# A change to a kernel

A Trainium2 kernel in Tile. Each change is traced through the code before it is run; then its result is given, and at the end why.

## The inputs

From the reference program:

~~~python
D_MODEL = 2048
BATCH = 1
SEQ = 256
DEPTH = 1
DA_HEADS = 4
DA_HD = 64
DA_W = DA_HEADS * 2 * DA_HD
SW_HEADS = 8
SW_KV = 2
SW_HD = 64
WINDOW = 128
SW_QW = SW_HEADS * SW_HD
SW_KW = SW_KV * SW_HD
MB_HEADS = 8
MB_HD = 64
MB_W = MB_HEADS * MB_HD
MB_BLOCK = 256
MB_TOPK = 3
MB_CHUNK = 32
Q_BLOCK = 128
N_BUCKETS = 32
MAX_DIST = 128
N_ATT_HEADS = DA_HEADS + SW_HEADS + MB_HEADS
N_BRANCH = 3
IN_W = 3 * DA_W + SW_QW + 2 * SW_KW + 3 * MB_W + N_BRANCH * D_MODEL
D_FF = 5632
CONV_W = 3
EPS = 1e-6
DEPTH_2 = 2
N_MIXERS = 2
GRID_W = 64
N_META = 16
NORM_EPS = 1e-6
ATTN_HEADS = 16
ATTN_KV_HEADS = 8
ATTN_GROUP = ATTN_HEADS // ATTN_KV_HEADS
ATTN_HEAD_DIM = 128
ATTN_WIDTH = ATTN_HEADS * ATTN_HEAD_DIM
ATTN_KV_WIDTH = ATTN_KV_HEADS * ATTN_HEAD_DIM
ATTN_IN = 2 * ATTN_WIDTH + 2 * ATTN_KV_WIDTH
ROPE_THETA = 10000.0
ROPE_AXIS_DIM = ATTN_HEAD_DIM // 2
GLA_HEADS = 4
GLA_KEY_DIM = D_MODEL // 2
GLA_VALUE_DIM = D_MODEL
GLA_HEAD_K = GLA_KEY_DIM // GLA_HEADS
def setup_inputs(seed=0):
    out = dict(first_inputs(seed))
    for name, value in second_inputs(seed + 1).items():
        if name != "x":
            out[name + "_2"] = value
    return out
def setup_inputs(seed=0):
    import zlib
    import numpy as np
    out = dict(_drawn_inputs(seed))
    spreads = {}
    factors = {'sinks': 4.641,
     'post_ffn_g': 3.465,
     'post_norm_2': 3.469,
     'attn_q_norm_2': 8.0,
     'attn_k_norm_2': 8.0,
     'gla_gk_bias_2': 2.671,
     'gla_o_norm_2': 6.124}
    for name, (base, spread) in spreads.items():
        noise = np.random.default_rng([zlib.crc32(name.encode()), seed]).standard_normal(out[name].shape)
        drawn = base * np.exp(spread * noise) if base else spread * noise
        out[name] = __import__('jax').numpy.asarray(drawn.astype(out[name].dtype))
    for name, factor in factors.items():
        out[name] = (out[name] * factor).astype(out[name].dtype)
    return out
~~~

## The kernel

This version passes the check below. Parts that the changes do not touch are left out, as marked.

~~~python
import math
from contextlib import ExitStack
import numpy as np
import concourse.bass as bass
import concourse.tile as tile
from concourse import mybir
F32 = mybir.dt.float32
F32R = mybir.dt.float32r
AF = mybir.ActivationFunctionType
ALU = mybir.AluOpType
AX = mybir.AxisListType
PSUM = bass.MemoryType.PSUM
DRAM = bass.MemoryType.DRAM
P = 128
D = 2048
S = 256
NM = 16
T2 = S + NM
DFF = 5632
EPS = 1e-6
NEG = -1e30
NT1 = [(0, 128), (128, 128)]
NT2 = [(0, 128), (128, 128), (256, 16)]
_COLS = [
    ("pre_mix_g", 16), ("post_mix_g", 16), ("pre_ffn_g", 16), ("post_ffn_g", 16),
    ("pre_norm0", 16), ("post_norm0", 16), ("pre_norm1", 16), ("post_norm1", 16),
    ("b_gate", 48), ("conv_w0", 88), ("conv_w1", 88), ("conv_w2", 88), ("conv_b", 88),
    ("subln", 1), ("q_norm", 1), ("q_norm_s", 1), ("k_norm", 1), ("k_norm_s", 1), ("o_norm", 4), ("neg_up", 1), ("late", 1),
]
COL = {}
_n = 0
for _name, _w in _COLS:
    COL[_name] = _n
    _n += _w
NCOL = _n
class Net:
    def __init__(self, tc, ctx, d, out):
        self.tc, self.nc, self.d, self.out = tc, tc.nc, d, out
        self.const = ctx.enter_context(tc.tile_pool(name="const", bufs=1))
        self.wp = ctx.enter_context(tc.tile_pool(name="wp", bufs=1))
        self.gp = ctx.enter_context(tc.tile_pool(name="gp", bufs=1))
        self.sm = ctx.enter_context(tc.tile_pool(name="sm", bufs=1))
        self.dr = ctx.enter_context(tc.tile_pool(name="dr", bufs=1, space=DRAM))
        self.alt = 0
        self.held, self.hold = 0, (None, None)
        self.floor = 0
        self.pre = {}
        self.later, self.wait = [], 0
    def grp(self, T, name, dt=F32, n=4):
        return self.gp.tile([P, n, T], dt, tag="g", bufs=NG, name=name)
    def early(self, *tiles):
        for t in tiles:
            self.nc.gpsimd.memset(t[0:1, 0, 0:1].bitcast(F32), 0.0)
    def mm(self, name):
        return self.ps.tile([P, 512], F32, tag="mm", bufs=MMB, name=name)
    def ms(self, name):
        return self.ps.tile([P, 512], F32, tag="ms", bufs=8 - MMB, name=name)
    def small(self, shape, name, bufs=2, dt=F32):
        return self.sm.tile(shape, dt, tag=name, bufs=bufs, name=name)
    def temp(self, shape, name, bufs=2, dt=F32, tag=None):
        return self.tmp.tile(shape, dt, tag=tag or name, bufs=bufs, name=name)
    def col(self, name, i=0):
        c = COL[name] + i
        return self.cols[:, c:c + 1]
    def colb(self, name, i, n, T):
        c = COL[name] + i
        return self.cols[:, c:c + n, None].to_broadcast([P, n, T])
    def copy(self, out, in_):
        self.alt ^= 1
        if self.alt:
            self.nc.scalar.activation(out, in_, AF.Copy)
        else:
            self.nc.vector.tensor_copy(out, in_)
    def wquad(self, w, g, q, ncols=512, kc=4):
        with self.tc.high_priority(offset=max(0, min(PRI, self.tc.cur_priority - self.floor))):
            return self.wquad_(w, g, q, ncols, kc)
    def wquad_(self, w, g, q, ncols, kc):
        nc = self.nc
        parts = []
        for j in range(0, kc, 2):
            raw = self.wp.tile([P, 2, 512], F32, tag="raw", bufs=RAWB, name="raw")
            load = nc.sync.dma_start(raw[:, :, :ncols], w[g, q, :, j * ncols:(j + 2) * ncols].rearrange("p (k c) -> p k c", c=ncols))
            if self.later and self.wait <= 0:
                to, x = self.later.pop(0)
                self.after(nc.sync.dma_start(to, x), load)
            self.wait -= 1
            wh = self.wp.tile([P, 2, 512], F32R, tag="wh", bufs=HLB, name="wh")
            wl = self.wp.tile([P, 2, 512], F32R, tag="wl", bufs=HLB, name="wl")
            r = raw[:, :, :ncols]
            a = nc.scalar.activation(wh[:, :, :ncols], r, AF.Copy)
            v = nc.vector.tensor_sub(wl[:, :, :ncols], r, wh[:, :, :ncols].bitcast(F32))
            if self.held:
                self.held -= 1
                self.after(a, self.hold[0])
                self.after(v, self.hold[1])
            for i in range(2):
                parts.append((wh[:, i, :ncols], wl[:, i, :ncols]))
        return parts
    def load_half(self, w, g, q, j, queue):
        raw = self.gp.tile([P, 2, 512], F32, tag="g", bufs=NG, name="rawa")
        queue.dma_start(raw, w[g, q, :, j * 512:j * 512 + 1024].rearrange("p (k c) -> p k c", c=512))
        return raw
    def split_half(self, raw):
        wh = self.gp.tile([P, 2, 512], F32R, tag="g", bufs=NG, name="wha")
        wl = self.gp.tile([P, 2, 512], F32R, tag="g", bufs=NG, name="wla")
        self.nc.scalar.activation(wh, raw, AF.Copy)
        self.nc.vector.tensor_sub(wl, raw, wh.bitcast(F32))
        return [(wh[:, i], wl[:, i]) for i in range(2)]
    def ahead(self, w, g, n):
        raws = [self.load_half(w, g, q, j, self.nc.gpsimd) for q in range(n) for j in (0, 2)]
        parts = [self.split_half(r) for r in raws]
        self.pre[id(w), g] = [parts[2 * q] + parts[2 * q + 1] for q in range(n)]
    def first(self, w, xs, ah, al, gname, n):
        nc, d = self.nc, self.d
        raws = []
        for g in range(4):
            for j in (0, 2):
                if g == 0:
                    nc.sync.dma_start(xs[g][:, j:j + 2, :], d["x"][:, 4 * g + j:4 * g + j + 2, :])
                elif j == 0:
                    nc.sync.dma_start(xs[g], d["x"][:, 4 * g:4 * g + 4, :])
                if g < n:
                    raws.append(self.load_half(w, 0, g, j, nc.sync))
        self.floor = self.tc.cur_priority
        parts = []
        for g in range(4):
            if g < n:
                parts.append(self.split_half(raws[2 * g]))
            self.split(xs[g], gname, 4 * g, ah[g], al[g], S)
            if g < n:
                parts.append(self.split_half(raws[2 * g + 1]))
        self.pre[id(w), 0] = [parts[2 * q] + parts[2 * q + 1] for q in range(n)]
    def after(self, i, prev):
        if prev is not None:
            self.tc.add_manual_dep(i.ins, prev.ins.name, mybir.DependencyInfo(
                mybir.DependencyClass.NoSync, mybir.DependencyReason.DATA), reason="order")
        return i
    def gemm(self, w, g, KQ, ah, al, T, ncols=512, t0=0, name="mm", kc=4, tail=False):
        nc = self.nc
        nch = (ncols + P - 1) // P
        per = 2 if T == S else 1
        tiles = [self.mm(f"{name}{i}") for i in range((nch + per - 1) // per)]
        pre = self.pre.pop((id(w), g), [])
        for q in range(KQ):
            parts = pre[q] if q < len(pre) else self.wquad(w, g, q, ncols, kc)
            js, cs = range(kc), range(nch)
            order = [(p, j, c) for j in js for c in cs for p in (0, 2, 1)]
            if ORD and q < len(pre):
                order = [(p, j, c) for j in js for pp in ((0, 1), (2,)) for c in cs for p in pp]
            if tail and q == KQ - 1:
                order = [(p, j, c) for c in cs for j in js for p in (0, 2, 1)]
            for p, j, c in order:
                wh, wl = parts[j]
                a = (al if p == 2 else ah)[q][:, j, t0:t0 + T]
                m = min(P, ncols - c * P)
                o = tiles[c // per][:m, (c % per) * T:(c % per) * T + T]
                first = q == 0 and j == 0 and p == 0 and c % per == 0
                last = q == KQ - 1 and j == kc - 1 and p == 1 and (c % per == per - 1 or c == nch - 1)
                nc.tensor.matmul(o, (wl if p == 1 else wh)[:, c * P:c * P + m], a, start=first, stop=last, skip_group_check=True)
        out = []
        for i, t in enumerate(tiles):
            n = min(per, nch - i * per)
            out.append((t[:, :n * T].rearrange("p (c t) -> p c t", t=T), i * per, n))
        return out
    def gemm_tok(self, w, g, KQ, ah, al, name="mt"):
        nc = self.nc
        tiles = [self.mm(f"{name}{i}") for i in range(2)]
        for q in range(KQ):
            for j, (wh, wl) in enumerate(self.wquad(w, g, q)):
                first, last = (q == 0 and j == 0), (q == KQ - 1 and j == 3)
                for t in range(2):
                    h, l = ah[q][:, j, t * P:t * P + P], al[q][:, j, t * P:t * P + P]
                    nc.tensor.matmul(tiles[t], h, wh, start=first, stop=False)
                    nc.tensor.matmul(tiles[t], l, wh, start=False, stop=False)
                    nc.tensor.matmul(tiles[t], h, wl, start=False, stop=last)
        return tiles
    def rcols(self, sq, toks, inv_d, name="rc"):
        return self.rcols_n([sq], toks, inv_d, name)
    def colsum(self, pc, sq, toks, first, last, i=0):
        n = len(toks)
        for j, (t0, m) in enumerate(toks):
            self.nc.tensor.matmul(pc[:m, i * n + j:i * n + j + 1], sq[:, t0:t0 + m], self.ones[:, 0:1],
                                  start=first and i == 0 and j == 0, stop=last, skip_group_check=True)
    def rcols_n(self, sqs, toks, inv_d, name):
        pc = self.ms("pc")
        for i, sq in enumerate(sqs):
            self.colsum(pc, sq, toks, True, True, i)
        return self.rpow(pc, len(sqs), toks, inv_d, name)[0]
    def rcols_t(self, xs, toks, inv_d, name):
        nc = self.nc
        n, k = len(toks), len(xs)
        ss = self.small([P, 16], name + "s")
        for j, (t0, m) in enumerate(toks):
            pt = self.ms("ptn")
            for i, x in enumerate(xs):
                nc.tensor.transpose(pt[:m, i * P:(i + 1) * P], x[:, t0:t0 + m], self.ident)
            junk = self.small([P, 4 * P], "junk", bufs=1)
            for i in range(k):
                nc.scalar.activation(junk[:m, i * P:(i + 1) * P], pt[:m, i * P:(i + 1) * P], AF.Square,
                                     accum_out=ss[:m, i * n + j:i * n + j + 1])
        return self.rpow(ss, k, toks, inv_d, name)[0]
    def rpow(self, pc, k, toks, inv_d, name):
        nc = self.nc
        n = len(toks)
        c = self.small([P, 16], name + "c")
        full = n if toks[-1][1] == P else n - 1
        if full < n:
            nc.vector.memset(c[:, :n * k], 1.0)
        pv = pc[:, :n * k].rearrange("p (i j) -> p i j", j=n)
        cv = c[:, :n * k].rearrange("p (i j) -> p i j", j=n)
        v = nc.vector.tensor_scalar(cv[:, :, :full], pv[:, :, :full], inv_d, EPS, op0=ALU.mult, op1=ALU.add)
        if full < n:
            m = toks[-1][1]
            nc.vector.tensor_scalar(cv[:m, :, full:], pv[:m, :, full:], inv_d, EPS, op0=ALU.mult, op1=ALU.add)
        r = self.small([P, 16], name)
        nc.gpsimd.tensor_tensor(r[:, :n * k], c[:, :n * k], self.mhalf[:, :n * k], op=ALU.pow)
        return r, v
    def bcast(self, r, i0, toks, out):
        for j, (t0, m) in enumerate(toks):
            self.nc.tensor.transpose(out[:, t0:t0 + m], r[:m, i0 + j:i0 + j + 1].to_broadcast([m, P]), self.ident[:m, :m])
    def rrow(self, sq, T, inv_d, name):
        toks = NT1 if T == S else NT2
        r = self.rcols(sq, toks, inv_d)
        pb = self.ms("pb")
        self.bcast(r, 0, toks, pb)
        R = self.small([P, T2], name, bufs=1)
        self.nc.vector.tensor_copy(R[:, :T], pb[:, :T])
        return R[:, :T], r
    def split(self, x, gname, gi, hi, lo, T, n=4):
        nc = self.nc
        for i in range(n):
            g = self.col(gname, gi + i)
            nc.scalar.activation(hi[:, i, :], x[:, i, :], AF.Copy, scale=g)
            nc.vector.scalar_tensor_tensor(lo[:, i, :], x[:, i, :], g, hi[:, i, :].bitcast(F32), op0=ALU.mult, op1=ALU.subtract)
    def sumsq(self, acc, x, T, first, n=4):
        nc = self.nc
        sq = self.grp(T, "sq")
        nc.scalar.activation(sq[:, :n, :T], x, AF.Square)
        eng = nc.vector if SQV else nc.gpsimd
        for i in range(n):
            if first and i == 1:
                eng.tensor_add(acc, sq[:, 0, :T], sq[:, 1, :T])
            elif not first or i:
                eng.tensor_add(acc, acc, sq[:, i, :T])
    def out_norm(self, w, KQ, yh, yl, T, gname, name, nxt=None):
        nc = self.nc
        toks = NT1 if T == S else NT2
        acc = self.small([P, T2], "acc", bufs=2)[:, :T]
        zs = []
        for g in range(4):
            z = self.grp(T, f"{name}z{g}")
            zs.append(z)
            if nxt and g == nxt[3]:
                self.ahead(*nxt[:3])
            tiles = self.gemm(w, g, KQ, yh, yl, T, name=name, tail=g == 3)
            for pv, c0, n in tiles:
                sq = self.small([P, 2, T2], "sqz", bufs=2)
                for i in range(n):
                    c = c0 + i
                    gain = self.col(gname, g * 4 + c)
                    nc.scalar.activation(sq[:, i, :T], pv[:, i, :], AF.Square)
                    if g == 3 and c == 3:
                        stat = self.ms("stat")
                        self.colsum(stat, acc, toks, True, False)
                        self.colsum(stat, sq[:, i, :T], toks, False, True)
                        r, _ = self.rpow(stat, 1, toks, 1.0 / D, "rc")
                        pb = self.ms("pb")
                        self.bcast(r, 0, toks, pb)
                    elif g == 0 and c == 0:
                        nc.vector.tensor_copy(acc, sq[:, 0, :T])
                    else:
                        nc.vector.tensor_add(acc, acc, sq[:, i, :T])
                    nc.vector.tensor_scalar(z[:, c, :], pv[:, i, :], gain, None, op0=ALU.mult)
        self.floor = self.tc.cur_priority
        return zs, pb
    def resid(self, zs, pb, xs, T, gname, name):
        nc = self.nc
        T1 = xs[0].shape[2]
        toks = NT1 if T1 == S else NT2
        R = self.small([P, T2], "Rz", bufs=1)[:, :T]
        nc.scalar.activation(R, pb[:, :T], AF.Copy)
        chain = {}
        def keep(eng, i):
            chain[eng] = self.after(i, chain.get(eng))
# ... lines 285 to 287 left out
        def mul(c):
            g, k = divmod(c, 4)
            zz, x = zs[g][:, k, :T], xs[g][:, k, :T]
            keep("v", nc.vector.tensor_mul(zz, zz, pb[:, :T] if c < 2 else R))
            if c < POOLC:
                keep("v", nc.vector.tensor_add(x, x, zz))
            else:
                keep("p", nc.gpsimd.tensor_add(x, x, zz))
        def high(c):
            g, k = divmod(c, 4)
            keep("a", nc.scalar.activation(hs[g][:, k, :], xs[g][:, k, :], AF.Copy, scale=self.col(gname, c)))
            if c == 3:
                acc = self.grp(T1, "acc4")
                sqs.append(acc)
            if k == 3:
                sq = sqs[0] if g == 0 else self.grp(T1, "sq")
                keep("a", nc.scalar.activation(sq, xs[g], AF.Square))
                if g:
                    sqs.append(sq)
        def low(c):
            g, k = divmod(c, 4)
            keep("v", nc.vector.scalar_tensor_tensor(ls[g][:, k, :], xs[g][:, k, :], self.col(gname, c), hs[g][:, k, :].bitcast(F32),
                                                     op0=ALU.mult, op1=ALU.subtract))
# ... lines 311 to 329 left out
        R = self.small([P, T2], "Rn", bufs=1)
# ... lines 331 to 333 left out
    def evac(self, out, pv, R, n, T, scale=None):
        Rb = R[:, None, :T].to_broadcast([P, n, T])
        if scale is None:
            self.nc.vector.tensor_mul(out, pv, Rb)
        else:
            self.nc.vector.scalar_tensor_tensor(out, pv, scale, Rb, op0=ALU.mult, op1=ALU.mult)
    def project(self, w, gi, ah, al, R, T, name, first=False):
        t = self.grp(T, name)
        for pv, c0, n in self.gemm(w, gi, 4, ah, al, T, name=name):
            if first:
                self.nc.scalar.activation(t[:, c0:c0 + n, :], pv, AF.Copy)
            else:
                self.evac(t[:, c0:c0 + n, :], pv, R, n, T)
        if first:
            self.evac(t, t, R, 4, T)
        return t
    def consts(self):
        nc, d = self.nc, self.d
        self.cols = self.const.tile([P, NCOL], F32, name="cols")
        nc.scalar.dma_start(self.cols[:, :16], d["cols"][:, :16])
        nc.gpsimd.dma_start(self.cols[:, 16:], d["cols"][:, 16:])
        self.ident = self.const.tile([P, P], F32, name="ident")
        nc.gpsimd.dma_start(self.ident, d["ident"])
        self.ones = self.const.tile([P, 1], F32, name="ones")
        nc.vector.memset(self.ones, 1.0)
        self.mhalf = self.const.tile([P, 16], F32, name="mhalf")
        nc.vector.memset(self.mhalf, -0.5)
    def bias_rows(self):
        nc, d = self.nc, self.d
        W = 384
        tab = self.gp.tile([32, 20], F32, tag="g", bufs=NG, name="tab")
        oh = self.gp.tile([32, W], F32, tag="g", bufs=NG, name="oh")
        mk = self.gp.tile([20, W], F32, tag="g", bufs=NG, name="mk")
# ... lines 367 to 372 left out
        rows = self.dr.tile([20, W], F32, name="rows")
        nc.gpsimd.dma_start(rows, mk)
        skew = self.dr.tile([20, P * (W + 1)], F32, name="skew")
# ... lines 376 to 378 left out
    def bias_tile(self, h0):
        W = 384
        t = self.grp(S, f"bias{h0}")
        sk = self.skew[h0:h0 + 4, :P * W].rearrange("h (p w) -> p h w", w=W)[:, :, P - 1:P - 1 + S]
        self.nc.gpsimd.dma_start(t, sk)
        return t
    def softmax4(self, maps, sinks=None):
        nc = self.nc
        E = self.temp([P, 4, 384], "E", bufs=2)
        mx = self.temp([P, 8], "mx", bufs=2)
        sums = self.temp([P, 8], "sums", bufs=2)
        for i, (q, k, b) in enumerate(maps):
# ... lines 391 to 395 left out
            nc.vector.tensor_tensor_reduce(out=E[:, i, 256:384], in0=sp[:, 256:384], in1=b[:, 128:256], scale=1.0, scalar=-3e38,
                                           op0=ALU.add, op1=ALU.max, accum_out=mx[:, 2 * i + 1:2 * i + 2])
        if sinks is not None:
            sk = sinks[:, :, None].to_broadcast([P, 4, 2])
            mv = mx.rearrange("p (h t) -> p h t", t=2)
# ... lines 401 to 406 left out
        for i in range(4):
            for t, sl in ((0, slice(0, 256)), (1, slice(256, 384))):
                c = 2 * i + t
                nc.scalar.activation(E[:, i, sl], E[:, i, sl], AF.Exp, bias=nm[:, c:c + 1], accum_out=sums[:, c:c + 1])
        if sinks is not None:
            nc.vector.tensor_add(sums, sums, es)
        ri = self.temp([P, 8], "ri", bufs=2)
        nc.vector.reciprocal(ri, sums)
        return E, ri
    def scaled(self, E, ri, i):
        for t, sl in ((0, slice(0, 256)), (1, slice(256, 384))):
            c = 2 * i + t
            self.nc.vector.tensor_scalar(E[:, i, sl], E[:, i, sl], ri[:, c:c + 1], None, op0=ALU.mult)
    def pv(self, pr, v, out):
        nc = self.nc
        pt = self.ms("pt")
        nc.tensor.transpose(pt[:, 0:128], pr[:, 256:384], self.ident)
        nc.tensor.transpose(pt[:, 128:256], pr[:, 0:128], self.ident)
        nc.tensor.transpose(pt[:, 256:384], pr[:, 128:256], self.ident)
        pts = self.temp([P, 384], "pts", bufs=2)
        self.copy(pts, pt[:, :384])
        nc.tensor.matmul(out[:, 0:256], v[:, 0, :], pts[:, 0:256], start=True, stop=False)
        nc.tensor.matmul(out[:, 128:256], v[:, 1, :], pts[:, 256:384], start=False, stop=True)
    def to_parts(self, x, name, T=S):
        hi, lo = self.grp(T, name + "h", F32R), self.grp(T, name + "l", F32R)
        return hi, lo
    def put_parts(self, x, hi, lo):
        self.nc.scalar.activation(hi, x, AF.Copy)
        self.nc.vector.tensor_sub(lo, x, hi.bitcast(F32))
    def block1_mix(self):
# ... lines 437 to 440 left out
        al = [self.grp(S, f"al{g}", F32R) for g in range(4)]
        self.first(w_in, xs, ah, al, "pre_mix_g", START)
        acc = self.small([P, T2], "acc", bufs=2)
        for g in range(4):
# ... lines 445 to 464 left out
        def proj(gi, name, scale=None, ncols=512):
            t = self.grp(S, name)
            for pv, c0, n in self.gemm(w_in, gi, 4, ah, al, S, name=name) if ncols == 512 else \
                    self.gemm(d["w_in_b"], 0, 4, ah, al, S, ncols=ncols, name=name):
                self.evac(t[:, c0:c0 + n, :], pv, R, n, S, scale)
            return t
        def proj_tok(gi, name):
            v = self.gp.tile([P, 2, 512], F32, tag="g", bufs=NG, name=name)
            for t, pt in enumerate(self.gemm_tok(w_in, gi, 4, ah, al, name)):
                nc.vector.tensor_scalar(v[:, t, :], pt, rc[:, t:t + 1], None, op0=ALU.mult)
            return v
# ... lines 476 to 504 left out
        def pair_attention(q, kf, vf, h0s, sinks, name):
# ... lines 506 to 508 left out
            for u, h0 in enumerate(h0s):
                bias = self.bias_tile(h0)
                maps = [(q[64 * (i % 2):64 * (i % 2) + 64, 2 * u + i // 2, :], kf(u, i), bias[:, i, :]) for i in range(4)]
                E, ri = self.softmax4(maps, None if sinks is None else sinks[:, 4 * u:4 * u + 4])
                for i in range(4):
                    if i % 2 == 0:
# ... lines 515 to 523 left out
        vb = self.gp.tile([P, 2, P], F32, tag="g", bufs=NG, name="vb")
# ... lines 525 to 528 left out
        ybh, ybl = pair_attention(qb, lambda u, i: kvb[64 * (i % 2):64 * (i % 2) + 64, 0, :],
                                  lambda u, i: vb[:, :, 64 * (i % 2):64 * (i % 2) + 64], (4, 8), snk, "yb")
        qc, kc, vc = proj(4, "qc", 0.125), proj(5, "kc"), proj_tok(6, "vc")
        ych, ycl = pair_attention(
            qc, lambda u, i: kc[64 * (i % 2):64 * (i % 2) + 64, 2 * u + i // 2, :],
            lambda u, i: vc[:, :, 64 * (4 * u + i):64 * (4 * u + i) + 64], (12, 16), None, "yc")
        dump(self, "ya", yah, yal); dump(self, "yb", ybh, ybl); dump(self, "yc", ych, ycl)
# ... lines 536 to 538 left out
        for b, (w_o, yh, yl) in enumerate(((d["w_oa"], yah, yal), (d["w_ob"], ybh, ybl), (d["w_oc"], ych, ycl))):
            for g in range(4):
# ... lines 541 to 549 left out
                for pv, c0, n in self.gemm(w_o, g, 1, [yh], [yl], S, name="wo"):
                    thv, mv = th[:, c0:c0 + n, :], mix[g][:, c0:c0 + n, :]
                    dst = mv if b == 0 else thv
                    nc.vector.scalar_tensor_tensor(dst, thv, 1.0, pv, op0=ALU.add, op1=ALU.mult)
                    if b:
# ... lines 555 to 566 left out
    def stash(self, xs, name):
        t = self.dr.tile([P, 16, xs[0].shape[2]], F32, name=name)
        for g in range(4):
            self.later.append((t[:, 4 * g:4 * g + 4, :], xs[g]))
        self.wait = WAIT
        return t
    def unstash(self, t, name, meta=None):
        xs = []
        T = t.shape[2]
        for g in range(4):
            x = self.grp(T if meta is None else T2, f"{name}{g}")
            self.nc.gpsimd.dma_start(x[:, :, :T], t[:, 4 * g:4 * g + 4, :])
            if meta is not None:
                self.nc.gpsimd.dma_start(x[:, :, T:], meta[:, 4 * g:4 * g + 4, :])
            xs.append(x)
        return xs
# ... lines 583 to 616 left out
    def attn2(self, zs, pb, xs):
# ... lines 618 to 629 left out
        def proj(gi, name):
            return self.project(w, gi, ah, al, R, T2, name, gi == 4)
        def rotated(x, n, name):
            rot = self.grp(T2, name + "rot")
            for a, b in ((0, 32), (32, 0), (64, 96), (96, 64)):
                nc.gpsimd.dma_start(rot[a:a + 32], x[b:b + 32])
            t = tabs[n]
            nc.vector.tensor_mul(rot, rot, t[:, None, 1, :].to_broadcast([P, 4, T2]))
            nc.vector.tensor_mul(x, x, t[:, None, 0, :].to_broadcast([P, 4, T2]))
            nc.vector.tensor_add(x, x, rot)
# ... lines 640 to 650 left out
        vh = [self.gp.tile([P, 2, 512], F32R, tag="g", bufs=NG, name=f"vh{t}") for t in range(2)]
        vl = [self.gp.tile([P, 2, 512], F32R, tag="g", bufs=NG, name=f"vl{t}") for t in range(2)]
        vm = self.gp.tile([96, 2, 512], F32R, tag="g", bufs=NG, name="vm")
# ... lines 654 to 703 left out
        def thrice(out, x, r):
            n = x.shape[1]
            nc.vector.tensor_tensor(out.rearrange("p a (s u) -> p a s u", s=3), x[:, :, None, :].to_broadcast([x.shape[0], n, 3, 32]),
                                    r[:, :, None, None].to_broadcast([x.shape[0], n, 3, 32]), op=ALU.mult)
        def softmax(g):
            i, j = divmod(g, 2)
            q, qs, _ = qp[i]
            k = ks[g // 4][:, g % 4, :]
            E = self.temp([P, 4, T2 + 96], "E")
# ... lines 713 to 727 left out
        def values(g, E):
            i, j = divmod(g, 2)
            o, mq = os[i], qp[i][2]
            ptm = self.ms("ptm")
# ... lines 732 to 736 left out
            for h in range(2):
# ... lines 738 to 750 left out
                for b in range(2):
                    for x, y in ((vh, ph), (vl, ph), (vh, pl)):
                        nc.tensor.matmul(po[:, :T2], x[b][:, g // 4, cs], y[:, b, :], start=b == 0 and x is vh and y is ph, stop=False)
                nc.tensor.matmul(po[:, :T2], vm[:, g // 4, cs], pm[:, h, :], start=False, stop=True)
                self.copy(o[:, 2 * j + h, :], po[:, :T2])
        queries(0)
        Es = [softmax(0)]
        for g in range(8):
            if g % 2 == 0 and g < 6:
                queries(g // 2 + 1)
            if g < 7:
# ... lines 762 to 768 left out
    def stacked(self, out, x, low, gain=None):
        nc = self.nc
        rows = slice(32 * low, 32 * low + 32)
        if gain is None:
            nc.scalar.activation(out, x, AF.Copy)
            nc.vector.tensor_sub(out[rows], x[rows], out[rows].bitcast(F32))
        else:
            nc.scalar.activation(out, x, AF.Copy, scale=gain[:96])
            nc.vector.scalar_tensor_tensor(out[rows], x[rows], gain[rows], out[rows].bitcast(F32), op0=ALU.mult, op1=ALU.subtract)
    def stacked_t(self, out, xs, low, gain=None):
        nc = self.nc
        n = len(xs)
        x3 = self.temp([P, n, 96], "x3", bufs=1, tag="pm")
        for c in range(n):
            nc.gpsimd.tensor_copy(x3[:, c].rearrange("p (s u) -> p s u", s=3), xs[c][:, None, T2 - 32:T2].to_broadcast([P, 3, 32]))
        pt = self.ms("ptm")
        for c in range(n):
            nc.tensor.transpose(pt[:96, c * P:(c + 1) * P], x3[:, c], self.ident)
        self.stacked(out, pt[:96, :n * P], low, gain)
# ... lines 788 to 804 left out
    def gla(self, zs, pb, xs):
# ... lines 806 to 809 left out
        traw = self.gp.tile([P, 6, P], F32, tag="g", bufs=NG, name="traw")
        rlr = self.gp.tile([P, 16, 32], F32, tag="g", bufs=NG, name="rlr")
        uraw = [self.gp.tile([98, 2, 512], F32, tag="g", bufs=NG, name=f"uraw{i}") for i in range(2)]
# ... lines 813 to 822 left out
        wlr = self.gp.tile([P, 16, 64], F32R, tag="g", bufs=NG, name="wlr")
# ... lines 824 to 829 left out
        for i in range(2):
            hi = self.gp.tile([98, 2, 512], F32R, tag="g", bufs=NG, name=f"uhi{i}")
            up = self.gp.tile([98, 2, 512], F32R, tag="g", bufs=NG, name=f"up{i}")
# ... lines 833 to 835 left out
        tri = self.gp.tile([P, 6, P], F32R, tag="g", bufs=NG, name="tri")
# ... lines 837 to 840 left out
        for k in range(16):
            both = (wlr[:, k, :], ah, 64), (wlr[:, k, :32], al, 32)
            for wt, a, n in both if k == 0 else both[::-1]:
                nc.tensor.matmul(plr[:n, :T2], wt, a[k // 4][:, k % 4, :], start=k == 0 and n == 64, stop=k == 15 and n == 64,
                                 skip_group_check=True)
        lrf = self.gp.tile([64, T2], F32, tag="g", bufs=NG, name="lrf")
# ... lines 847 to 854 left out
        for i, t0, m, name in ((0, 0, P, "gf0"), (0, P, P, "gf1"), (0, S, NM, "gm"), (1, 0, P, "gb0"), (1, P, P, "gb1")):
            g = self.gp.tile([P, 2, 512], F32, tag="g", bufs=NG, name=name)
            e = self.gp.tile([P, 2, 512], F32, tag="g", bufs=NG, name=name + "e")
# ... lines 858 to 871 left out
        for g, e, m, name in gates:
            nc.vector.tensor_sub(g[:m], g[:m], e[:m])
            hi = self.gp.tile([P, 2, 512], F32R, tag="g", bufs=NG, name=name + "h")
# ... lines 875 to 878 left out
            else:
                lo = self.gp.tile([P, 2, 512], F32R, tag="g", bufs=NG, name=name + "l")
# ... lines 881 to 889 left out
        at = []
        am = self.gp.tile([96, 4, S], F32R, tag="g", bufs=NG, name="am")
        for h in range(4):
# ... lines 893 to 897 left out
                def sums(out, g, a, b):
                    for i, p in enumerate(g):
                        nc.tensor.matmul(out, p[:, cs], tri[:, a:b, :], start=i == 0, stop=i == 1)
# ... lines 901 to 906 left out
                x0, x1, xb = xd[:, 0:400], xd[:, 400:656], xd[:, 656:1168]
                nd = self.temp([P, 512], "nd")
                self.after(nc.scalar.activation(x0, p0[:, 0:400], AF.Exp), prev)
                nc.scalar.activation(nd[:, 0:128], p0[:, 0:128], AF.Exp, scale=-1.0)
                nc.scalar.activation(x1, p1[:, 0:256], AF.Exp)
                nc.scalar.activation(nd[:, 128:256], p1[:, 0:128], AF.Exp, scale=-1.0)
                nc.scalar.activation(xb, pb, AF.Exp)
                nc.scalar.activation(nd[:, 256:512], pb[:, 128:384], AF.Exp, scale=-1.0)
                q0, q1, k0, k1 = q[:, 0:P], q[:, P:S], k[:, 0:P], k[:, P:S]
                km = self.temp([P, 2, 96], "km", bufs=3)
                nc.gpsimd.memset(km, 0.0)
                k3 = km.rearrange("p t (s u) -> p t s u", s=3)[:, :, :, NM:]
                nc.vector.tensor_mul(k3[:, 0], x0[:, None, 384:400].to_broadcast([P, 3, NM]),
                                     k[:, None, S:T2].to_broadcast([P, 3, NM]))
                nc.vector.tensor_scalar(k3[:, 1], k3[:, 0], x0[:, 255:256], None, op0=ALU.mult)
                def two(x, y, n):
                    v = x.rearrange("p (a t) -> p a t", a=n)
                    nc.vector.tensor_mul(v, v, y[:, None, :].to_broadcast([P, n, P]))
                two(x0[:, 0:256], q0, 2)
                two(x0[:, 256:384], k0, 1)
                two(x1, q1, 2)
                two(xb[:, 0:256], q0, 2)
                two(xb[:, 256:384], q1, 1)
                two(xb[:, 384:512], k1, 1)
                nv = nd.rearrange("p (a s t) -> p a s t", a=2, s=2)
                kv = k[:, None, 0:S].to_broadcast([P, 2, S]).rearrange("p a (s t) -> p a s t", s=2)
                nc.vector.tensor_mul(nv, nv, kv)
                dec.append(dict(qf=(x0[:, 0:128], x1[:, 0:128]), qs=(x0[:, 128:256], x1[:, 128:256]), ke=x0[:, 256:384],
                                qb=(xb[:, 128:256], xb[:, 256:384]), qbo=xb[:, 0:128], kbo=xb[:, 384:512],
                                kf=(nd[:, 0:128], nd[:, 128:256]), kb=(nd[:, 256:384], nd[:, 384:512]),
                                km=(km[:, 0], km[:, 1])))
            pd, pm = self.ms("pd"), self.ms("pm")
            def two_chunks(out, kk, qq):
                for i, e in enumerate(dec):
                    nc.tensor.matmul(out, kk(e), qq(e), start=i == 0, stop=i == 1)
            for t in range(2):
                two_chunks(pd[:, 256 * t:256 * t + 128], lambda e: e["kf"][t], lambda e: e["qf"][t])
                two_chunks(pd[:, 256 * t + 128:256 * t + 256], lambda e: e["kb"][t], lambda e: e["qb"][t])
            two_chunks(pm[:, 0:128], lambda e: e["ke"], lambda e: e["qs"][1])
            two_chunks(pm[:, 128:256], lambda e: e["kbo"], lambda e: e["qbo"])
            for t in range(2):
                two_chunks(pm[:96, 256 + 128 * t:384 + 128 * t], lambda e: e["km"][t], lambda e: e["qs"][t])
            a0 = self.temp([P, 2, S], "a0")
            for t in range(2):
                dg = a0[:, t, 128 * t:128 * t + 128]
                nc.vector.tensor_copy(dg, pd[:, 256 * t + 128:256 * t + 256])
                nc.vector.copy_predicated(dg, le, pd[:, 256 * t:256 * t + 128])
            nc.vector.tensor_copy(a0[:, 0, 128:256], pm[:, 0:128])
            nc.vector.tensor_copy(a0[:, 1, 0:128], pm[:, 128:256])
            aa = self.gp.tile([P, 2, 2, S], F32R, tag="g", bufs=NG, name=f"a{h}")
            nc.scalar.activation(aa[:, 0], a0, AF.Copy)
            nc.vector.tensor_sub(aa[:, 1], a0, aa[:, 0].bitcast(F32))
            self.stacked(am[:, h], pm[:96, 256:512], 2)
            at.append(aa)
        os, ros = [], []
        for h in range(4):
            v = self.grp(T2, f"v{h}")
            for pv, c0, n in self.gemm(w, 4 + h, 4, ah, al, T2, name="v"):
                self.evac(v[:, c0:c0 + n, :], pv, R, n, T2)
            vh = self.gp.tile([P, 2, 512], F32R, tag="g", bufs=NG, name=f"vh{h}")
            vl = self.gp.tile([P, 2, 512], F32R, tag="g", bufs=NG, name=f"vl{h}")
            vm = self.temp([96, 512], "vm", dt=F32R, tag="a0")
            for t in range(2):
                pt = self.ms("pt")
                for c in range(4):
                    nc.tensor.transpose(pt[:, c * P:(c + 1) * P], v[:, c, t * P:(t + 1) * P], self.ident)
                nc.scalar.activation(vh[:, t], pt, AF.Copy)
                nc.vector.tensor_sub(vl[:, t], pt, vh[:, t].bitcast(F32))
            self.stacked_t(vm, [v[:, c, :] for c in range(4)], 1)
            aa = at[h]
            o = self.grp(S, f"o{h}")
            acc = self.small([P, T2], "acc", bufs=2)[:, :S]
            for b in range(2):
                po = self.ms("po")
                for c in range(2):
                    cs = slice((2 * b + c) * P, (2 * b + c + 1) * P)
                    ov = po[:, c * S:(c + 1) * S]
                    for t in range(2):
                        for x, p in ((vh, 0), (vl, 0), (vh, 1)):
                            nc.tensor.matmul(ov, x[:, t, cs], aa[:, p, t, :], start=t == 0 and p == 0 and x is vh, stop=False)
                    nc.tensor.matmul(ov, vm[:, cs], am[:, h, :], start=False, stop=True)
                pov = po.rearrange("p (c t) -> p c t", c=2)
                sq = self.small([P, 2, T2], "sqz", bufs=2)
                nc.scalar.activation(sq[:, :, :S], pov, AF.Square)
                nc.vector.tensor_copy(o[:, 2 * b:2 * b + 2, :], pov)
                if b == 0:
                    nc.vector.tensor_add(acc, sq[:, 0, :S], sq[:, 1, :S])
                else:
                    nc.vector.tensor_add(acc, acc, sq[:, 0, :S])
                    nc.vector.tensor_add(acc, acc, sq[:, 1, :S])
            r = self.rcols(acc, NT1, 1.0 / 512)
            pb = self.ms("pb")
            self.bcast(r, 0, NT1, pb)
            for c in range(4):
                nc.vector.scalar_tensor_tensor(o[:, c, :], o[:, c, :], self.col("o_norm", c), pb[:, :S], op0=ALU.mult, op1=ALU.mult)
            os.append(o)
        yh, yl = self.gated(os, w, 8, ah, al, R, S, ("nd", 2), ("a0", 2))
        dump(self, "y1", yh, yl)
        xs = self.unstash(h1, "h1r")
        zs, pb = self.out_norm(d["gla_w_out"], 4, yh, yl, S, "post_norm1", "wgo")
        Rb = pb[:, None, :S].to_broadcast([P, 4, S])
        for g in range(4):
            zz = zs[g]
            nc.vector.tensor_mul(zz, zz, Rb)
            (nc.gpsimd if g in (0, 2) else nc.vector).tensor_add(zz, zz, xs[g])
            nc.sync.dma_start(self.out[:, 4 * g:4 * g + 4, :], zz)
NG = 28
MMB = 4
HELD = 4
HC = 13
NXTG = (2, 2, 2)
ORD = True
NPRE = (2, 2, 2)
LAG = 3
START = 2
SQV = True
POOLC = 4
PRI = 400
TLS = True
RAWB = 4
WAIT = 16
HLB = 3
DUMP = None
def dump(net, name, hi, lo=None):
    if DUMP is None or name not in DUMP:
        return
    hi = hi if isinstance(hi, list) else [hi]
    lo = lo if isinstance(lo, list) or lo is None else [lo]
    T = hi[0].shape[2]
    o = net.nc.dram_tensor("dump_" + name, [P, 4 * len(hi), T], F32, kind="ExternalOutput").ap()
    for g, h in enumerate(hi):
        t = net.sm.tile([P, 4, T], F32, tag="dump", bufs=1, name="dump")
        if lo is None:
            net.nc.vector.tensor_copy(t, h)
        else:
            net.nc.vector.tensor_add(t, h.bitcast(F32), lo[g].bitcast(F32))
        net.nc.sync.dma_start(o[:, 4 * g:4 * g + 4, :], t)
def body(ctx, tc, d, out):
    net = Net(tc, ctx, d, out)
    net.consts()
    with tc.tile_pool(name="ps", bufs=1, space=PSUM) as net.ps:
        with tc.tile_pool(name="t1", bufs=1) as net.tmp:
            r = net.block1_mix()
        if STOP == 1:
            return
        with tc.tile_pool(name="t2", bufs=1) as net.tmp:
            r = net.ffn(*r)
        if STOP == 2:
            return
        with tc.tile_pool(name="t3", bufs=1) as net.tmp:
            r = net.attn2(*r)
        if STOP == 3:
            return
        with tc.tile_pool(name="t4", bufs=1) as net.tmp:
            net.gla(*r)
STOP = 0
def _groups(w, cols=512, kc=4):
    K, N = w.shape
    w = w.reshape(K // (P * kc), kc, P, N // cols, cols)
    return np.ascontiguousarray(w.transpose(3, 0, 2, 1, 4)).reshape(N // cols, K // (P * kc), P, kc * cols)
def _by_chunk(v):
    return np.asarray(v).reshape(-1, P).T
def _layout(inputs):
    a = {k: np.asarray(v) for k, v in inputs.items()}
    m = {}
    m["x"] = np.ascontiguousarray(a["x"][0].T.reshape(16, P, S).transpose(1, 0, 2))
    w = a["w_in"][0]
    qb = w[:, 1536:2048].reshape(D, 8, 64)
    heads = [0, 4, 1, 5, 2, 6, 3, 7]
    qb = qb[:, heads].reshape(D, 512)
    m["w_in"] = _groups(np.concatenate([w[:, 0:1536], qb, w[:, 2304:]], axis=1))
    m["w_in_b"] = _groups(w[:, 2048:2304], 256)
    m["w_oa"] = _groups(a["w_oa"][0])
    m["w_ob"] = _groups(a["w_ob"][0].reshape(8, 64, D)[heads].reshape(512, D))
    m["w_oc"] = _groups(a["w_oc"][0])
    m["w_out"] = _groups(a["w_out"][0])
    wu = _groups(a["w_up"][0])
    m["w_up"] = np.ascontiguousarray(wu.reshape(2, 11, *wu.shape[1:]).swapaxes(0, 1)).reshape(wu.shape)
    m["w_down"] = _groups(a["w_down"][0])
    m["sinks"] = np.ascontiguousarray(a["sinks"][0][heads])
    order = [0, 1, 2, 3] + [4 + h for h in heads] + list(range(12, 20))
    m["rel_bias_table"] = np.ascontiguousarray(a["rel_bias_table"][:, order])
    for n in ("lam_q1", "lam_k1", "lam_q2", "lam_k2"):
        m[n] = np.ascontiguousarray(a[n][0])
    swap = np.arange(P).reshape(4, 32)[[1, 0, 3, 2]].reshape(-1)
    cols = {
        "pre_mix_g": a["pre_mix_g"][0], "post_mix_g": a["post_mix_g"][0], "pre_ffn_g": a["pre_ffn_g"][0],
        "post_ffn_g": a["post_ffn_g"][0], "pre_norm0": a["pre_norm_2"][0], "post_norm0": a["post_norm_2"][0],
        "pre_norm1": a["pre_norm_2"][1], "post_norm1": a["post_norm_2"][1], "b_gate": a["b_gate"][0],
        "conv_w0": a["conv_w"][0, 0], "conv_w1": a["conv_w"][0, 1], "conv_w2": a["conv_w"][0, 2],
        "conv_b": a["conv_b"][0], "subln": a["diff_subln_g"][0], "q_norm": a["attn_q_norm_2"][0],
        "q_norm_s": a["attn_q_norm_2"][0][swap], "k_norm": a["attn_k_norm_2"][0],
        "k_norm_s": a["attn_k_norm_2"][0][swap], "o_norm": a["gla_o_norm_2"][0],
        "late": (np.arange(P) % 32 >= 16).astype(np.float32), "neg_up": -np.isin(np.arange(P), [*range(64, 96), 97]).astype(np.float32),
    }
    m["cols"] = np.ascontiguousarray(np.concatenate([_by_chunk(cols[n]) for n, _ in _COLS], axis=1))
    m["meta"] = np.ascontiguousarray(a["meta_tokens_2"].T.reshape(16, P, NM).transpose(1, 0, 2))
    m["attn_w_in"] = _groups(a["attn_w_in_2"][0])
    m["attn_w_out"] = _groups(a["attn_w_out_2"][0])
    wg = a["gla_w_in_2"][0]
    m["gla_w_in"] = _groups(wg[:, :6144])
    m["gla_w_lr"] = np.ascontiguousarray(wg[:, 6144:].reshape(16, P, 32).transpose(1, 0, 2))
    m["gla_w_out"] = _groups(a["gla_w_out_2"][0])
    up = np.zeros((2, 98, 1024), np.float32)
    for i in range(2):
        for b in range(3):
            up[i, 32 * b + 16 * i:32 * b + 16 * i + 16] = a["gla_gk_up_2"][0, i]
        up[i, 96:98] = a["gla_gk_bias_2"][0, i]
    m["gk_up"] = up
    inv = 10000.0 ** (-np.arange(0, 64, 2, dtype=np.float32) / np.float32(64))
    tok = np.arange(S, dtype=np.float32)
    ang = np.zeros((4, 32, T2), np.float32)
    ang[0:2, :, :S] = (np.floor(tok / 64)[None] * inv[:, None])[None]
    ang[2:4, :, :S] = (np.mod(tok, 64)[None] * inv[:, None])[None]
    sin = np.sin(ang)
    sin[0::2] *= -1
    m["rope"] = np.ascontiguousarray(np.stack([np.cos(ang).reshape(P, T2), sin.reshape(P, T2)], axis=1).astype(np.float32))
    i, j = np.arange(P)[:, None], np.arange(P)[None]
    mid = P // 2
    between = lambda lo, hi: ((lo < i) & (i <= hi)).astype(np.float32)
    tri = np.stack([
        between(mid, j) - between(j, mid), (i <= j) * 1.0, (i > j) * 1.0,
        (i >= j) * 1.0, between(j - 1, mid - 1) - between(mid - 1, j - 1), (i < j) * 1.0,
    ], axis=1) / 16.0
    m["tri"] = np.ascontiguousarray(tri.astype(np.float32))
    m["tri16"] = np.tile(np.pad((i > j)[:16, :16].astype(np.float32) / 16.0, ((16, 0), (0, 0))), (2, 1))
    m["le"] = np.ascontiguousarray((i <= j).astype(np.int32))
    m["ident"] = np.eye(P, dtype=np.float32)
    dist = 255 - np.arange(384)
    n = np.maximum(dist, 1)
    big = 16 + (np.log(n / 16.0) / math.log(128 / 16) * 16).astype(np.int64)
    bucket = np.where(dist < 16, np.maximum(dist, 0), np.minimum(big, 31))
    m["onehot"] = ((np.arange(32)[:, None] == bucket[None]) & (dist >= 0)).astype(np.float32)
    ok = np.broadcast_to(dist >= 0, (20, 384)).copy()
    ok[4:12] &= dist < 128
    m["maskrow"] = np.where(ok, 0.0, NEG).astype(np.float32)
    return m
def build(m):
    import concourse.bacc as bacc
    nc = bacc.Bacc("TRN2", target_bir_lowering=False, num_devices=1)
    d = {}
    for name, v in m.items():
        d[name] = nc.dram_tensor(f"in_{name}_dram", v.shape, mybir.dt.from_np(v.dtype), kind="ExternalInput").ap()
    out = nc.dram_tensor("out_0_dram", (P, 16, S), F32, kind="ExternalOutput").ap()
    with tile.TileContext(nc, schedule_with_timeline_sim=TLS) as tc, ExitStack() as ctx:
        body(ctx, tc, d, out)
    return nc
def kernel(**inputs):
    from concourse.bass_utils import run_bass_kernel_spmd as _run
    m = _layout(inputs)
    nc = build(m)
    r = _run(nc, [{f"in_{k}_dram": v for k, v in m.items()}], core_ids=[0])
    y = r.results[0]["out_0_dram"]
    return np.ascontiguousarray(y.transpose(1, 0, 2).reshape(D, S).T)[None]
~~~

## The check

Each version is built for the chip and then run in the instruction-level simulator with its race detector on. The run must end, and the outputs must be finite and agree with the reference within bounds. A version can fail by a data race, a semaphore race, a deadlock, NaN or inf, wrong values, a read of memory that it has not written, or a refusal by the build. The simulator fills memory that was never written with NaN and refuses most reads of bytes that still belong to an earlier tile. Tile gives a tile its slot at its first write; tiles of one tag take their slots in the order in which the code first writes them, while other ready work may be reordered; a deadlock over slots is found when the kernel is built.

## Change 1, to the kernel above

~~~diff
--- before.py
+++ after.py
@@ -138,7 +138,7 @@
     def gemm(self, w, g, KQ, ah, al, T, ncols=512, t0=0, name="mm", kc=4, tail=False):
         nc = self.nc
         nch = (ncols + P - 1) // P
-        per = 2 if T == S else 1
+        per = 2 if T == S and not tail else 1
         tiles = [self.mm(f"{name}{i}") for i in range((nch + per - 1) // per)]
         pre = self.pre.pop((id(w), g), [])
         for q in range(KQ):
@@ -1024,7 +1024,7 @@
 PRI = 400
 TLS = True
 RAWB = 4
-WAIT = 16
+WAIT = 6
 HLB = 3
 DUMP = None
 def dump(net, name, hi, lo=None):
~~~

### Trace

1. The hunks.
   - `gemm`: `per` becomes 1 when `tail` is set and T is 256. It touches the number of "mm" PSUM tiles, the matmul output columns, the start/stop flags and the returned `(view, c0, n)` list.
   - `WAIT` goes from 16 to 6. It touches only `self.wait` in `stash`, hence where `wquad_` emits the deferred `nc.sync.dma_start(to, x)`.

2. Tile count. In the printed code only `out_norm` passes the flag, with `tail=g == 3`. There `ncols` is 512, so `nch` is 4. Before, T=256 gave `(4+1)//2` = 2 tiles; now it gives 4. The tag "mm" has `bufs=MMB` = 4, each tile `[P, 512]` F32 being one 2 KiB bank. "ms" keeps the other 4, so the eight banks are unchanged.

3. Do four tiles at once starve? At g=2 the gemm has two tiles; at g=3 the first writes come in order c=0,1,2,3 during q=0. The slots of g=1 and g=2 must be released for them. Their readers are `nc.scalar.activation(sq[:, i, :T], pv[:, i, :], AF.Square)` and the `tensor_scalar` into `z`, both written earlier and depending on nothing from g=3. TensorE may wait at c=2, but the awaited work needs no later matmul. For T=272 `per` was already 1, four tiles per gemm for every g, so the printed count fits the pool.

4. Indices. `o = tiles[c // 1][:m, (c % 1) * T : ... + T]` is columns 0..255 of tile c, for c = 0, 1, 2, 3. The list gives `t[:, :256]` rearranged with one chunk, `c0` = i, `n` = 1. All written columns are read and no others.

5. Flags. `first` needs q=0, j=0, p=0 and `c % 1 == 0`, so each of the four banks gets exactly one start. By the Trainium skill's PSUM page a first matmul clears the bits of the whole bank on the quadrants written. Formerly chunk 1 of a bank relied on chunk 0's clear; now each chunk has its own bank and its own clear. Does any start come after another group's partial sum in that bank? With one chunk per bank, no. In each order used, p=0 of j=0 precedes the other products of that chunk, the `pre` order included (`(0, 1)` then `(2,)`).
   `last` at q=KQ-1, j=3, p=1 holds for each c, since `c % per == per - 1` is 0 == 0. In the tail order `(0, 2, 1)` p=1 is the final product of each chunk; stop is thus the last write per bank.

6. Consumer in `out_norm`. For g=3 the loop now has four trips with `n` = 1, `i` = 0. Trip 0: c=0, and g is not 0, so `tensor_add(acc, acc, sq[:, 0])`. Trips 1 and 2 add likewise. Trip 3: `g == 3 and c == 3`, the statistic uses `acc` plus `sq[:, 0, :T]`. Is any chunk lost from the sum? Chunks 0 to 2 are in `acc`, chunk 3 enters through the second `colsum`. Fifteen plus one chunks, complete. `z[:, c, :]` gets all four columns. `sqz` has two buffers and now rotates four times; each tile's readers are the add or the `colsum`, all issued before a third tile needs the slot. Only element 0 of each is written and read, so nothing unwritten is touched.

7. Bank conflicts. Tile's dependencies serialise same-bank accesses of two engines within one tile; reading chunk 0 now shares no bank with TensorE writing chunk 1.

8. `WAIT`. After `stash`, load 1 checks wait 6, load 7 checks 0, so stores follow loads 7, 8, 9, 10 rather than 17 to 20. Could the store take `xs` before its value is final? The store's place in code is still after the `stash` call. Whether some write of `xs` falls between that call and load 7 lies in left-out lines of `ffn`, `attn2` and `gla`; no printed line writes `xs` after `resid`'s `tensor_add(x, x, zz)`.

9. Can the store block the SP queue for ever? It waits for the writers of `xs`. `self.after(..., load)` makes it follow load 7 on the same queue. Load 7 needs a "raw" slot out of 4, hence the split of load 3, one of those held (`HELD` = 4) behind `self.hold`. The printed lines do not show what the hold is set to. The writers of `xs` in `resid` need `zs`, `pb` and old `xs`, none of which needs a later weight load. No cycle appears.

10. Read side. `unstash` reads the DRAM tile through tracked dependencies, and emitting the stores sooner only leaves more loads between. The four pops finish at load 10 instead of 20, so fewer loads are needed before the list drains.

11. Weighing. No fault was found. The riskiest new access is the third and fourth "mm" tile of the tail gemm, closed by the evacuations of g=1 and g=2 that need nothing later; next is the earlier store, whose `stash` call site is unseen. The forecast is that the version passes.

Verdict before the run: it passes the check (chance of passing: 90 in 100).

### Result

The version deadlocked.

~~~text
DeadlockException: Deadlock detected!
Tile rawa_14494 (needed by I-14495, InstDMACopy from kernel.py::101) is waiting for a slot of tag 'g' of pool 'gp' (bufs=28); all of that tag's slots are held by fh0_7882, fh10_13122, fh1_8406, fh2_8930, fh3_9454, fh4_9978, fh5_10502, fh6_11026, fh7_11550, fh8_12074, fh9_12598, fl0_7883, fl10_13123, fl1_8407, fl2_8931, fl3_9455, fl4_9979, fl5_10503, fl6_11027, fl7_11551, fl8_12075, fl9_12599, wdnz0_13139, wdnz1_13816, x1r0_13126, x1r1_13129, x1r2_13132, x1r3_13135.
Tile wdn2_15197 (needed by I-15217, InstMatmult from kernel.py::159) is waiting for a slot of tag 'mm' of pool 'ps' (bufs=4); all of that tag's slots are held by wdn0_14518, wdn0_15195, wdn1_14519, wdn1_15196.
Tile wh_15267 (needed by I-15269, InstActivation from kernel.py::90) is waiting for a slot of tag 'wh' (without tag= or offset=, a tile's tag is its name) of pool 'wp' (bufs=3); all of that tag's slots are held by wh_15201, wh_15207, wh_15261.
Tile raw_15385 (needed by I-15386, InstDMACopy from kernel.py::82) is waiting for a slot of tag 'raw' (without tag= or offset=, a tile's tag is its name) of pool 'wp' (bufs=4); all of that tag's slots are held by raw_15265, raw_15319, raw_15325, raw_15379.
If the tiles on a line above must be live at the same time, raise bufs= for their tag or give some of them another tag.
  line 1157, in kernel: nc = build(m)
  line 1151, in build: with tile.TileContext(nc, schedule_with_timeline_sim=TLS) as tc, ExitStack() as ctx:
~~~

## Trying a fix

Tag "g" is full: 11 `fh`, 11 `fl`, `wdnz0`, `wdnz1` and 4 `x1r` are 28 of `NG` = 28. At g=2 `ahead` writes `rawa` first, and `wdnz2` is first written only in the later evacuation, so it queues behind `rawa`. A slot comes free only when the g=3 gemm has last read `fh0` or `fl0`. Meanwhile the unevacuated g=2 chunks hold two of four "mm" slots. Before, g=3 needed two more; the new `per` line makes it four, so `wdn2` waits for g=2, g=2 for "g", "g" for g=3. The full `wh` and `raw` tags follow from the stalled matmuls. The two extra accumulators need banks that g=2 does not hold. Tag "ms" has four, and `out_norm` then needs just `stat` and `pb`; raising `MMB` would shrink "ms" everywhere.

~~~diff
--- before.py
+++ after.py
@@ -140,5 +140,5 @@
         nch = (ncols + P - 1) // P
         per = 2 if T == S and not tail else 1
-        tiles = [self.mm(f"{name}{i}") for i in range((nch + per - 1) // per)]
+        tiles = [(self.ms if tail and T == S and i > 1 else self.mm)(f"{name}{i}") for i in range((nch + per - 1) // per)]
         pre = self.pre.pop((id(w), g), [])
         for q in range(KQ):
~~~

Chunks 0 and 1 of the g=3 gemm take the two "mm" slots beside g=2, chunks 2 and 3 take "ms" slots. Its matmuls can then finish and release `fh0` onward, which admits `rawa` and `wdnz2`. With `stat` and `pb` the "ms" tag reaches exactly four, a tight count. Earlier "ms" tiles should be released by readers that need no later gemm, though some lines are left out. Eight banks stay in use. The earlier stores by `WAIT` could still hide a fault, which seems unlikely. Chance of passing: 87 in 100.

The patched version passed the check.

The run confirms that two "ms" slots for chunks 2 and 3 let the tail gemm run beside the held g=2 pair; the patched version was not run on a chip. The patch cures the fault and keeps `per` = 1 and `WAIT` = 6. It gives up two spare "ms" slots during each 256-token tail gemm. Tail calls with T=272 still ask "mm" for four, as before the change, so a slot wait there would meet the same count.

## Why change 1 failed

The rule is that a PSUM slot comes free only once its evacuation has run, and the evacuation needs a slot for its output as well as the data. Tiles of one tag are first written in code order, so an output stands behind every tile of its tag that the code writes earlier.

The tail gemm must therefore fit in the PSUM slots that the previous group leaves, since it alone releases what `ahead` waits for. Before the change, two tiles of two chunks each did fit.

On a chip. The build stops while the instructions are being ordered, so no program exists and nothing reaches a chip.

The trace in hindsight. Step 3 went wrong. It says group 2's readers were "written earlier and depending on nothing from g=3". It checked what `tensor_scalar` reads, not that its output `z` needs a slot of tag "g". The printed code shows part of the link: `ahead` is called before the gemm inside `out_norm`, and for n = 2 it makes four `rawa` tiles plus eight `wha`/`wla` tiles, all in tag "g" and ahead of `z`. `DFF` = 5632 gives 11 row groups, hence 22 slots whose last reader is the tail gemm. With the two earlier `z` tiles that is 24, and even without any residual tile the four slots left are too few for the twelve of `ahead`.

Step 3 also rested on T=272 already using four tiles, without comparing tag "g" there. Step 11 repeated the claim, with "evacuations of g=1 and g=2 that need nothing later". The conclusion of steps 8 to 10 about `WAIT` fits the result: the patched version keeps 6 and passes.

To carry over. When a gemm takes more PSUM slots, follow each evacuation of the previous gemm to the slot its output needs, including tiles of that tag that the code first writes earlier, and check that freeing those slots does not need the enlarged gemm itself.
